# A change to a kernel

A Trainium2 kernel in Tile. Each change is traced through the code before it is run; then its result is given, and at the end why.

## The inputs

From the reference program:

~~~python
D_MODEL = 1024
BATCH = 1
SEQ = 256
DEPTH = 1
CHUNK = 64
Q_BLOCK = 128
ATT_WIDTH = D_MODEL // 2
ATT_HEAD_DIM = 64
ATT_HEADS = ATT_WIDTH // (2 * ATT_HEAD_DIM)
LRU_WIDTH = D_MODEL - ATT_WIDTH
LRU_BLOCKS = 8
LRU_BLOCK_DIM = LRU_WIDTH // LRU_BLOCKS
LRU_C = 8.0
CONV_WIDTH = 4
IN_COLS = 3 * ATT_WIDTH + 2 * LRU_WIDTH
N_EXPERTS = 32
TOP_K = 4
D_EXPERT = D_MODEL
SWIGLU_LIMIT = 7.0
SWIGLU_ALPHA = 1.702
EXPERT_BLOCK = 256
ALPHA = (2.0 * DEPTH) ** 0.25
BETA = (8.0 * DEPTH) ** -0.25
LN_EPS = 1e-5
SUBLN_EPS = 1e-5
kernel_name = "hybrid_diffattn_rglru_moe_deepnorm"
~~~

The reference program's inputs, by name, type and shape:

~~~text
x: float32 [1, 256, 1024]
ln0_g: float32 [1024]
ln0_b: float32 [1024]
w_in: float32 [1, 1024, 2560]
conv_w: float32 [1, 4, 512]
conv_b: float32 [1, 512]
w_rg_a: float32 [1, 8, 64, 64]
b_rg_a: float32 [1, 8, 64]
w_rg_x: float32 [1, 8, 64, 64]
b_rg_x: float32 [1, 8, 64]
lru_lambda: float32 [1, 512]
lam_q1: float32 [1, 64]
lam_k1: float32 [1, 64]
lam_q2: float32 [1, 64]
lam_k2: float32 [1, 64]
subln_g: float32 [1, 128]
w_out: float32 [1, 1024, 1024]
ln1_g: float32 [1, 1024]
ln1_b: float32 [1, 1024]
w_router: float32 [1, 1024, 32]
b_router: float32 [1, 32]
w_gu: float32 [1, 32, 1024, 2048]
b_gu: float32 [1, 32, 2048]
w_down: float32 [1, 32, 1024, 1024]
b_down: float32 [1, 32, 1024]
ln2_g: float32 [1, 1024]
ln2_b: float32 [1, 1024]
~~~

## The kernel

This version passes the check below. Parts that the changes do not touch are left out, as marked.

~~~python
import math
from contextlib import ExitStack
import concourse.bass as bass
import concourse.tile as tile
from concourse import mybir
from concourse._compat import with_exitstack
from concourse.masks import make_identity
F32 = mybir.dt.float32
F32R = mybir.dt.float32r
I32 = mybir.dt.int32
AF = mybir.ActivationFunctionType
OP = mybir.AluOpType
AX = mybir.AxisListType
ENG = mybir.EngineType
P = 128
D = 1024
T = 256
NT = T // P
KT = D // P
H = 4
NE = 32
CAP = 64
OCAP = 32
NX = 15
FIXED = 4
WIDE = 12
ALPHA = 2.0 ** 0.25
EPS = 1e-5
LAM_INIT = 0.8 - 0.6 * math.exp(-0.0)
BIG = 1e30
BIGGEST = 3.4028234663852886e38
NW1 = 6
LATE = 21
NPRE = 4
SLOTS = (0, 0, 0, 0, 2, 1, 0, 4, 0, 5)
NH = 6
NU = 4
FIN = (10, 12)
WARM = 9
SB = 4
LOP = ((0, 2, 3), (1, 3), (1, 3), (0, 1, 3), (0, 1, 2, 3), (0, 2), (1,))
RING = 1024
TKW = dict(schedule_with_timeline_sim=True)
GROUPS = [[e, e + 1] for e in range(0, NE, 2)]
@with_exitstack
def trunk(ctx, tc, x, ln0_g, ln0_b, w_in, conv_w, conv_b, w_rg_a, b_rg_a, w_rg_x, b_rg_x,
          lru_lambda, lam_q1, lam_k1, lam_q2, lam_k2, subln_g, w_out, ln1_g, ln1_b,
          w_router, b_router, w_gu, b_gu, w_down, b_down, ln2_g, ln2_b, out):
    nc = tc.nc
    ctx.enter_context(tc.manual_schedule(engines={ENG.PE, ENG.SP}))
    V, A, PE, G, SP = nc.vector, nc.scalar, nc.tensor, nc.gpsimd, nc.sync
    PSUM = bass.MemoryType.PSUM
    keep = ctx.enter_context(tc.tile_pool(name="keep", bufs=1))
    wpool = ctx.enter_context(tc.tile_pool(name="wpool", bufs=NW1, reuse_waits="tile"))
    sb, sa, sr = ExitStack(), ExitStack(), ExitStack()
    pb = sb.enter_context(tc.tile_pool(name="pb", bufs=1, side="right"))
    pr = sr.enter_context(tc.tile_pool(name="pr", bufs=1, side="right"))
    pa = sa.enter_context(tc.tile_pool(name="pa", bufs=1))
    s1p, s2p = ExitStack(), ExitStack()
    psp = s1p.enter_context(tc.tile_pool(name="psp", bufs=4, space=PSUM, side="right"))
    pss = s2p.enter_context(tc.tile_pool(name="pss", bufs=2, space=PSUM))
    wpool2 = []
    def f32(ap):
        return ap.bitcast(F32)
    def ps1(name):
        return psp.tile([P, 512], F32, tag="ps", name=name)
    def ps2(name):
        return pss.tile([P, 2, 512], F32, tag="sc", name=name)
    acc = [keep.tile([P, D], F32, name=f"acc{t}") for t in range(NT)]
    def kunit(t, name, shape=(P, D)):
        return keep.tile(list(shape), F32, tag=f"K{t}", name=name)
    def unit(tag, name, shape=(P, 4, T), dtype=F32):
        return pa.tile(list(shape), dtype, tag=tag, name=name)
    def wtile(name, pool=0):
        return (wpool, *wpool2)[pool].tile([P, 4096], F32, tag=f"w{pool}", name=name)
    def load_in(c, parts=1, between=()):
        src = w_in[0][:, c * 512:(c + 1) * 512].rearrange("(j p) n -> p j n", p=P)
        ws = []
        ww = wtile(f"win{c}").rearrange("p (h j n) -> p h j n", h=2, j=4)
        for h in range(2):
            w = ww[:, h]
            n = 4 // parts
            for i in range(0, 4, n):
                SP.dma_start(w[:, i:i + n], src[:, 4 * h + i:4 * h + i + n])
            ws.append(w)
            for dst, src_s in between if h == 0 else ():
                SP.dma_start(dst, src_s)
        return ws
    def load_out(c):
        ws = []
        ww = wtile(f"wout{c}").rearrange("p (h j n) -> p h j n", h=2, j=2)
        for h in range(2):
            w = ww[:, h]
            o = c * 512 + h * 256
            SP.dma_start(w, w_out[0][o:o + 256, :].rearrange("(j p) n -> p j n", p=P))
            ws.append(w)
        return ws
    def in_pair(c, jp):
        return win[c][jp // 2][:, 2 * (jp % 2):2 * (jp % 2) + 2]
    tmps = [pa.tile([P, 2, T], F32, tag="s", bufs=SB, name=f"xn{k2}") for k2 in range(SB)]
    wg = unit("W", "wg", (P, 2, 4, P))
    kT = unit("U1", "kT")
    qT = unit("U3", "qT")
    xo = unit("xo", "xo", (P, KT, T), F32R)
    lnb = [unit("A", "g0b", (P, D)), unit("B", "b0b", (P, D))]
    xc = unit("U4", "xc")
    xl = unit("U2", "xl", (P, 4, T + 3))
    distm = pa.tile([P, 384], F32, name="distm")
    lamt = pa.tile([1, 6, 64], F32, tag="s", bufs=SB, name="lamt")
    lamr, lam2 = lamt[:, 0:4], lamt[:, 4:6]
    rows_d = pa.tile([16, P], F32, tag="rows", name="rows_d")
    rows_c = pa.tile([32, P], F32, tag="rows", name="rows_c")
    rows_1 = keep.tile([16, P], F32, name="rows_1")
    row_s = pa.tile([1, P], F32, name="row_s")
    xf = x.rearrange("b (t p) d -> p (b t) d", p=P)
    xt = [kunit(t, f"x{t}") for t in range(NT)]
    for t in range(NT):
        for n in range(2):
            SP.dma_start(xt[t][:, n * 512:(n + 1) * 512], xf[:, t, n * 512:(n + 1) * 512])
    for i, r in enumerate((ln0_g, ln0_b)):
        SP.dma_start(rows_d[8 * i:8 * i + 8, :], r.rearrange("(k c) -> k c", c=P))
    win, wout = {}, {}
    win[0] = load_in(0, 2)
    lams4 = [(lamr[:, i, :], l) for i, l in enumerate((lam_q1, lam_k1, lam_q2, lam_k2))]
    win[1] = load_in(1)
    for dst, src in ((rows_c[0:16, :], conv_w[0].rearrange("w (b c) -> (w b) c", c=P)),
                     (rows_c[16:20, :], conv_b.rearrange("o (b c) -> (o b) c", c=P)),
                     (rows_c[20:24, :], b_rg_a[0].rearrange("(b two) d -> b (two d)", two=2)),
                     (rows_c[24:28, :], b_rg_x[0].rearrange("(b two) d -> b (two d)", two=2)),
                     (rows_c[28:32, :], lru_lambda.rearrange("o (b c) -> (o b) c", c=P))):
        SP.dma_start(dst, src)
    G.memset(wg, 0.0)
    wgs = [(wg[g * 64:(g + 1) * 64, i, :, g * 64:(g + 1) * 64],
            w[0].rearrange("(b two) c d -> two c b d", two=2)[g])
           for i, w in enumerate((w_rg_a, w_rg_x)) for g in range(2)]
    win[3] = load_in(3, between=lams4 + wgs)
    for i, r in enumerate((ln1_g, ln1_b)):
        SP.dma_start(rows_1[8 * i:8 * i + 8, :], r[0].rearrange("(k c) -> k c", c=P))
    SP.dma_start(row_s, subln_g)
    win[2] = load_in(2)
    win[4] = load_in(4)
    wout[0] = load_out(0)
    wr = pb.tile([P, KT, NE], F32, name="wr")
    SP.dma_start(wr.rearrange("p (d j) e -> p d (j e)", j=2), w_router[0].rearrange("(d p j) e -> p d (j e)", p=P, j=2))
    br = pb.tile([1, NE], F32, name="br")
    SP.dma_start(br, b_router)
    bgu = pa.tile([P, 2, 512], F32, tag="atto", name="bgu")
    bgs = [keep.tile([P, 512], F32R, name=f"bgu{i}") for i in range(2)]
    for b in range(2):
        for i in range(4):
            q = 2 * (i % 2) + b
            SP.dma_start(bgu[i * 32:(i + 1) * 32, b], b_gu[0][:, q * 512:(q + 1) * 512])
    wout[1] = load_out(1)
    nchunk = [0]
    W = {}
    seq = [(e, h) for e in range(NE - 2) for h in range(NH)]
    seq += [(NE - 2 + i // NU, i % NU) for i in range(2 * NU)]
    seq += [(e, h) for e in (NE - 2, NE - 1) for h in range(NU, NH)]
    def by_register(ex):
        return (w_gu[0][bass.ds(ex, 1)].rearrange("o (d p j) n -> p (o d) (j n)", p=P, j=2),
                w_down[0][bass.ds(ex, 1)].rearrange("o (g b p j) n -> p (o g) b (j n)", g=2, p=P, j=2))
    rows = {}
    def rows_of(e):
        if e not in rows:
            if e < FIXED:
                rows[e] = (w_gu[0, e].rearrange("(d p j) n -> p d (j n)", p=P, j=2),
                           w_down[0, e].rearrange("(g b p j) n -> p g b (j n)", g=2, p=P, j=2))
            else:
                rows[e] = by_register(nc.values_load(who[0][0:1, e:e + 1], engines=[ENG.SP], min_val=0, max_val=NE - 1))
        return rows[e]
    who = []
    def load_chunk():
        i = nchunk[0]
        nchunk[0] += 1
        e, h = seq[i]
        w = wtile(f"we{e}_{h}", SLOTS[i % len(SLOTS)])
        gu, down = rows_of(e)
        if h < NU:
            SP.dma_start(w, gu[:, h])
            for j in range(2):
                W[e, 2 * h + j] = w[:, j * 2 * D:(j + 1) * 2 * D]
            return
        for g in range(2):
            s = down[:, g, h - NU]
            c = KT + 2 * (h - NU) + g
            W[e, c] = w[:, g * 2 * D:(g + 1) * 2 * D]
            for q in (slice(0, D), slice(D, 2 * D)) if (i, g) == (len(seq) - 1, 1) else (slice(0, 2 * D),):
                SP.dma_start(W[e, c][:, q], s[:, q])
    def w_dn(e, m, j, c0, n):
        return W[e, KT + m % 2 * 2 + m // 2][:, j * D + c0:j * D + c0 + n]
    for _ in range(NPRE):
        load_chunk()
    ident = keep.tile([P, P], F32, name="ident")
    make_identity(nc, ident)
    warm = keep.tile([P, 1], F32, name="warm")
    eps_t = keep.tile([P, 1], F32, name="eps_t")
    V.memset(eps_t, EPS)
    zero_t = keep.tile([P, 1], F32, name="zero_t")
    V.memset(zero_t, 0.0)
    A.activation(warm, eps_t, AF.Sqrt)
    ones = keep.tile([P, P], F32, name="ones")
    G.memset(ones, 1.0)
    G.iota(distm[:, 0:128], pattern=[[-1, 128]], base=0, channel_multiplier=1,
           allow_small_or_imprecise_dtypes=True)
    G.iota(distm[:, 128:384], pattern=[[-1, 256]], base=128, channel_multiplier=1,
           allow_small_or_imprecise_dtypes=True)
    before = pb.tile([P, P], F32, name="before")
    G.memset(before, 1.0)
    G.affine_select(out=before, in_=before, pattern=[[1, P]], compare_op=OP.is_gt, fill=0.0,
                    base=0, channel_multiplier=-1)
    iota2 = keep.tile([P, 2, CAP], F32, name="iota2")
    G.iota(iota2, pattern=[[0, 2], [1, CAP]], base=1, channel_multiplier=0,
           allow_small_or_imprecise_dtypes=True)
    sq = {}
    def ln_var(st, name, pool):
        mv = pool.tile([P, 2], F32, tag="mv", bufs=2, name=f"mv_{name}")
        V.bn_aggr(mv, st)
        rs = pool.tile([P, 1], F32, tag="rs", bufs=2, name=f"rs_{name}")
        sq[name] = A.activation(rs, mv[:, 1:2], AF.Sqrt, bias=eps_t, scale=1.0)
        return mv, rs
    def ln_finish(st, name, pool):
        mv, rs = ln_var(st, name, pool)
        V.reciprocal(rs, rs)
        return mv, rs
    def split(hi, src, lo, eng=None, act=True):
        if act:
            A.activation(hi, src, AF.Copy)
        else:
            V.tensor_copy(hi, src)
        return (eng or V).tensor_sub(lo, src, f32(hi))
    def bcast_row(ps, rows, j, start=True, stop=True):
        PE.matmul(ps, ident[:16, j:j + 1].to_broadcast([16, P]), rows, start=start, stop=stop, skip_group_check=True)
    def pairs(ap):
        return ap.rearrange("p (d q j) -> p d j q", q=P, j=2)
    def small_transpose(dst, src, ps, rows):
        PE.matmul(ps[:, :rows], src, ident[:rows, :rows], start=True, stop=True)
        V.tensor_copy(dst, ps[:, :rows])
    def pieces(name):
        return [pr.tile([P, 1024], F32R, tag=tag, bufs=n, name=f"{tag}{name}") for tag, n in (("hi", 4), ("lo", 3))]
    halves = {}
    def f32hi(c, jp):
        halves[c, jp] = [t.rearrange("p (j n) -> p j n", j=2) for t in pieces(f"{c}_{jp}")]
        return halves[c, jp][0]
    def split_lo(c, jp):
        hi, lo = halves[c, jp]
        (G if jp in LOP[c] else V).tensor_sub(lo, in_pair(c, jp), f32(hi))
    def split_in(c):
        last = None
        for jp in range(4):
            hi, lo = [t.rearrange("p (j n) -> p j n", j=2) for t in pieces(f"{c}_{jp}")]
            i = split(hi, in_pair(c, jp), lo, G if jp in LOP[c] else V)
            halves[c, jp] = hi, lo
            if jp not in LOP[c]:
                last = i
        return last
    def split_out(c):
        for j in range(4):
            if (c, j) == (1, 3):
                hi = pr.tile([P, 1024], F32R, tag="hi", bufs=4, name="hio1_3")
                lo = keep.tile([P, D], F32R, tag="K1", name="loo1_3")
            else:
                hi, lo = pieces(f"o{c}_{j}")
            split(hi, wout[c][j // 2][:, j % 2], lo, G if j in LOP[5 + c] else V)
            halves[5 + c, j] = hi, lo
    lps = [ps2(f"lnb{i}") for i in range(2)]
    wps = [lps[1][:, i] for i in range(2)]
    def busy(n, ps=None):
        for i in range(n):
            PE.matmul(wps[0][:, :P] if ps is None else ps, ident, ident, start=True, stop=True)
    busy(WARM)
    gb = pa.tile([P, 2, KT], F32, name="gb")
    hold = pr.tile([P, 1024], F32R, tag="hi", bufs=4, name="hold")
    V.memset(f32(hold[:, 0:1]), 0.0)
    xh = pr.tile([P, KT, T], F32R, tag="xh", name="xh")
    pst = [psp.tile([P, 2, T], F32, tag="ps", name=f"xT{k2}") for k2 in range(4)]
    st0 = [pa.tile([P, 2, 6], F32, tag="st", bufs=2, name=f"st0_{t}") for t in range(NT)]
    def stats(t, h):
        V.bn_stats(st0[t][:, h], xt[t][:, h * 512:(h + 1) * 512])
    def rows_n(t, mv, rs):
        V.tensor_scalar(xt[t], xt[t], mv[:, 0:1], rs, op0=OP.subtract, op1=OP.mult)
        for k in range(KT):
            PE.transpose(pst[k // 2][:, k % 2, t * P:(t + 1) * P], xt[t][:, k * P:(k + 1) * P], ident)
    def lnb_rows(i, ks):
        for k in ks:
            bcast_row(lps[i][:, k // 4, k % 4 * P:(k % 4 + 1) * P], rows_d, i * KT + k, k % 4 == 0)
    def scaled(k2):
        tmp = tmps[k2]
        for j in range(2):
            k = 2 * k2 + j
            if k2 % 2 == 0:
                A.activation(tmp[:, j], pst[k2][:, j], AF.Identity, bias=gb[:, 1, k:k + 1], scale=gb[:, 0, k:k + 1])
            else:
                V.tensor_scalar(tmp[:, j], pst[k2][:, j], gb[:, 0, k:k + 1], gb[:, 1, k:k + 1],
                                op0=OP.mult, op1=OP.add)
        if k2 % 2 == 0:
            A.activation(xh[:, 2 * k2:2 * k2 + 2], tmp, AF.Copy)
        else:
            V.tensor_copy(xh[:, 2 * k2:2 * k2 + 2], tmp)
    def rest(k2):
        sl = slice(2 * k2, 2 * k2 + 2)
        return V.tensor_sub(xo[:, sl], tmps[k2], f32(xh[:, sl]))
    with tc.manual_schedule(engines={ENG.DVE, ENG.Activation}):
        stats(0, 0)
        stats(0, 1)
        mv0, rs0 = ln_var(st0[0], "ln0_0", pa)
        stats(1, 0)
        V.reciprocal(rs0, rs0)
        rows_n(0, mv0, rs0)
        stats(1, 1)
        mv1, rs1 = ln_var(st0[1], "ln0_1", pa)
        PE.matmul(wps[1][:, :16], rows_d, ident[:16, :16], start=True, stop=True)
        lnb_rows(0, range(4))
        A.activation(gb.rearrange("p r k -> p (r k)"), wps[1][:, :16], AF.Copy)
        A.activation(f32hi(0, 0), in_pair(0, 0), AF.Copy)
        V.reciprocal(rs1, rs1)
        rows_n(1, mv1, rs1)
        lnb_rows(0, range(4, 8))
        lnb_rows(1, range(8))
        split_lo(0, 0)
        A.activation(f32hi(0, 1), in_pair(0, 1), AF.Copy)
        scaled(1)
        scaled(0)
        rest(0)
        split_lo(0, 1)
        rest(1)
        A.activation(f32hi(0, 2), in_pair(0, 2), AF.Copy)
        split_lo(0, 2)
        scaled(3)
        scaled(2)
        rest(2)
        ln_xo = rest(3)
        ln_hi = A.activation(f32hi(0, 3), in_pair(0, 3), AF.Copy)
        split_lo(0, 3)
    def passes(c, jp, j, k, m):
        hi, lo = halves[c, jp]
        ms = slice(m * P, (m + 1) * P)
        return (hi[:, j, ms], xh[:, k]), (hi[:, j, ms], xo[:, k]), (lo[:, j, ms], xh[:, k])
    def proj(c, ps, ks, ms=(0, 1, 2, 3)):
        for k in ks:
            for m in ms:
                for i, (a, b) in enumerate(passes(c, k // 2, k % 2, k, m)):
                    PE.matmul(ps[m // 2][:, m % 2], a, b, start=k == 0 and m % 2 == 0 and i == 0,
                              stop=k == KT - 1 and i == 2, skip_group_check=True)
    def pj(c):
        return [psp.tile([P, 2, T], F32, tag="ps", name=f"pj{c}_{h}") for h in range(2)]
    with tc.issue_after(ln_hi.ins):
        for i in range(2):
            A.activation(lnb[i].rearrange("p (a b) -> p a b", a=2), lps[i], AF.Copy)
    ps = pj(0)
    proj(0, ps, range(KT))
    for h in range(2):
        A.activation(qT[:, 2 * h:2 * h + 2], ps[h], AF.Copy, scale=0.125)
    lo1 = split_in(1)
    ps = pj(1)
    proj(1, ps, range(KT))
    for h in range(2):
        A.activation(kT[:, 2 * h:2 * h + 2], ps[h], AF.Copy)
    with tc.issue_after(lo1.ins):
        for t in range(NT):
            for n in range(2):
                ns = slice(n * 512, (n + 1) * 512)
                V.tensor_mul(acc[t][:, ns], xt[t][:, ns], lnb[0][:, ns])
                V.tensor_add(acc[t][:, ns], acc[t][:, ns], lnb[1][:, ns])
    lams = pa.tile([1, 2], F32, name="lams")
    lam1 = pa.tile([1, 1], F32, name="lam1")
    lam = pa.tile([P, 1], F32, name="lam")
    with tc.issue_after(ln_xo.ins):
        V.tensor_mul(lam2, lamr[:, 0::2, :], lamr[:, 1::2, :])
    V.tensor_reduce(lams, lam2, axis=AX.X, op=OP.add)
    A.activation(lams, lams, AF.Exp)
    V.tensor_sub(lam1, lams[:, 0:1], lams[:, 1:2])
    V.tensor_scalar(lam1, lam1, LAM_INIT, None, op0=OP.add)
    ps = ps2("ps_lam")[:, 0]
    PE.matmul(ps[:, 0:1], ones[0:1, :], lam1, start=True, stop=True)
    V.tensor_copy(lam, ps[:, 0:1])
    V.scalar_tensor_tensor(distm, distm, -1.0, distm, op0=OP.mult, op1=OP.max)
    G.memset(distm[0:64, 64:128], BIG)
    G.memset(distm[0:64, 320:384], BIG)
    sm = {}
    cols = (slice(0, 128), slice(128, 384))
    def scores(h):
        sc = ps2(f"sc{h}")
        for qt in range(NT):
            for m in range(2):
                ms = slice(m * 64, (m + 1) * 64)
                PE.matmul(sc[:, m, qt * P:qt * 256 + P], qT[ms, h, qt * P:(qt + 1) * P],
                          kT[ms, h, :P * (qt + 1)], start=True, stop=True)
        s = pa.tile([P, 2, 384], F32, tag="s", bufs=SB, name=f"s{h}")
        sm[h] = s
        V.scalar_tensor_tensor(s, distm[:, None, :].to_broadcast([P, 2, 384]), -(2.0 ** (-8.0 * (h + 1) / H)),
                               sc[:, :, :384], op0=OP.mult, op1=OP.add)
        mx = pa.tile([P, 2, 2], F32, tag="mx", bufs=2, name=f"mx{h}")
        zs = pa.tile([P, 2, 2], F32, tag="zs", bufs=2, name=f"zs{h}")
        for qt in range(NT):
            V.tensor_reduce(mx[:, qt], s[:, :, cols[qt]], axis=AX.X, op=OP.max, negate=True)
        for qt in range(NT):
            for m in range(2):
                sm["exp"] = A.activation(s[:, m, cols[qt]], s[:, m, cols[qt]], AF.Exp, bias=mx[:, qt, m:m + 1],
                                         scale=1.0, accum_out=zs[:, qt, m:m + 1])
        V.reciprocal(zs, zs)
        V.tensor_scalar(zs[:, :, 1], zs[:, :, 1], lam, None, op0=OP.mult)
        for qt in range(NT):
            V.tensor_scalar(s[:, 1, cols[qt]], s[:, 1, cols[qt]], zs[:, qt, 1:2], None, op0=OP.mult)
            V.scalar_tensor_tensor(s[:, 0, cols[qt]], s[:, 0, cols[qt]], zs[:, qt, 0:1], s[:, 1, cols[qt]],
                                   op0=OP.mult, op1=OP.subtract)
    split_in(3)
    V.memset(xl[:, :, 0:3], 0.0)
    xps = pj(3)
    proj(3, xps, range(0, 1))
    scores(0)
    scores(1)
    proj(3, xps, range(1, 3))
    pc = pa.tile([P, 8, 4], F32, name="pc")
    small_transpose(pc.rearrange("p r b -> p (r b)"), rows_c, ps1("pc_ps"), 32)
    scores(2)
    proj(3, xps, range(3, 5))
    scores(3)
    proj(3, xps, range(5, 8))
    for h in range(2):
        A.activation(xl[:, 2 * h:2 * h + 2, 3:], xps[h], AF.Copy)
    split_in(2)
    for b in range(4):
        V.tensor_scalar(xc[:, b], xl[:, b, 3:3 + T], pc[:, 3, b:b + 1], pc[:, 4, b:b + 1], op0=OP.mult, op1=OP.add)
        for w in range(3):
            V.scalar_tensor_tensor(xc[:, b], xl[:, b, w:w + T], pc[:, w, b:b + 1], xc[:, b],
                                   op0=OP.mult, op1=OP.add)
    csp = pa.tile([P, 4], F32, name="csp")
    e1 = pa.tile([P, 4], F32, name="e1")
    s1 = pa.tile([P, 4], F32, name="s1")
    z1 = pa.tile([P, 4], F32, name="z1")
    h1 = pa.tile([P, 4], F32, name="h1")
    ncsp = pa.tile([P, 4], F32, name="ncsp")
    V.scalar_tensor_tensor(e1, pc[:, 7], -1.0, pc[:, 7], op0=OP.mult, op1=OP.max)
    A.activation(e1, e1, AF.Exp, scale=-1.0)
    G.tensor_scalar(s1, e1, 2.0, None, op0=OP.add)
    V.reciprocal(s1, s1)
    G.tensor_mul(s1, s1, e1)
    G.tensor_mul(z1, s1, s1)
    G.memset(h1, 1.0 / 17)
    for n in (15, 13, 11, 9, 7, 5, 3, 1):
        G.tensor_mul(h1, h1, z1)
        G.tensor_scalar(h1, h1, 1.0 / n, None, op0=OP.add)
    G.tensor_mul(h1, h1, s1)
    G.tensor_scalar(h1, h1, 2.0, None, op0=OP.mult)
    G.tensor_scalar(csp, pc[:, 7], -1.0, 0.0, op0=OP.mult, op1=OP.max)
    G.tensor_add(csp, csp, h1)
    G.tensor_scalar(ncsp, csp, 8.0, None, op0=OP.mult)
    G.tensor_scalar(csp, csp, -8.0, None, op0=OP.mult)
    v_sb = unit("U2", "v_sb", (P, NT, 512))
    vps = [ps1(f"v{t}") for t in range(NT)]
    def values(ks):
        for k in ks:
            hi, lo = halves[2, k // 2]
            for t in range(NT):
                ts = slice(t * P, (t + 1) * P)
                for i, (a, b) in enumerate(((xh[:, k, ts], hi[:, k % 2]), (xo[:, k, ts], hi[:, k % 2]),
                                            (xh[:, k, ts], lo[:, k % 2]))):
                    PE.matmul(vps[t], a, b, start=k == 0 and i == 0, stop=k == KT - 1 and i == 2)
    def weights_t(h):
        ps = ps1(f"aT{h}")
        for i in range(3):
            PE.transpose(ps[:, i * P:(i + 1) * P], sm[h][:, 0, i * P:(i + 1) * P], ident)
        A.activation(sm[h][:, 1], ps[:, :384], AF.Copy)
    r_t = unit("A", "r_t")
    i_t = unit("B", "i_t")
    values((0, 1))
    weights_t(0)
    weights_t(1)
    values((2, 3))
    weights_t(2)
    values((4, 5))
    weights_t(3)
    for which, dst, bi in ((0, r_t, 5), (1, i_t, 6)):
        for h in range(2):
            ps = psp.tile([P, 2, T], F32, tag="ps", name=f"gate{which}_{h}")
            for m in range(2):
                PE.matmul(ps[:, m], wg[:, which, 2 * h + m], xc[:, 2 * h + m], start=True, stop=True)
            for m in range(2):
                b = 2 * h + m
                with tc.issue_after(sm["exp"].ins):
                    sig = A.activation(dst[:, b], ps[:, m], AF.Sigmoid, bias=pc[:, bi, b:b + 1])
        values((6 + which,))
    for t in range(NT):
        v_out = V.tensor_copy(v_sb[:, t], vps[t])
    split_in(4)
    th = kunit(0, "th", (P, 4, T))
    a2 = kunit(1, "a2", (P, 4, T))
    V.tensor_mul(i_t, i_t, xc)
    with tc.issue_after(sig.ins):
        for b in range(4):
            A.activation(th[:, b], r_t[:, b], AF.Tanh, scale=ncsp[:, b:b + 1])
        for b in range(4):
            aexp = A.activation(r_t[:, b], r_t[:, b], AF.Exp, scale=csp[:, b:b + 1])
    V.tensor_mul(a2, r_t, r_t)
    V.scalar_tensor_tensor(th, a2, 1.0, th, op0=OP.add, op1=OP.mult)
    with tc.issue_after(v_out.ins):
        for b in range(2):
            V.tensor_copy(bgs[b], bgu[:, b])
            V.tensor_sub(bgs[b][64:128, :], bgu[64:128, b], f32(bgs[b][64:128, :]))
    two = keep.tile([P, 64], F32, name="two")
    G.tensor_add(two, ident[:, 0:64], ident[:, 64:128])
    gps = pj(4)
    proj(4, gps, range(0, 2))
    gsub = pa.tile([P, 1], F32, name="gsub")
    gb1 = keep.tile([P, 2, KT], F32, name="gb1")
    ps = ps1("gb1_ps")
    small_transpose(gsub, row_s, ps, 1)
    V.tensor_scalar(gsub, gsub, 1.0 - LAM_INIT, None, op0=OP.mult)
    ps = ps1("gb1_ps")
    for j in range(2):
        for h in range(2):
            PE.matmul(ps[h * 64:(h + 1) * 64, 8 * j:8 * j + 8], rows_1.rearrange("r (q j) -> r j q", j=2)[:, j],
                      ident[:16, :16].rearrange("r (d h) -> r h d", h=2)[:, h], start=True, stop=True)
    V.tensor_copy(gb1.rearrange("p r (d j) -> p j (r d)", j=2), ps[:, :16].rearrange("p (j q) -> p j q", j=2))
    on = unit("U2", "on", (P, NT, H, P))
    ms = pa.tile([P, NT, H], F32, name="ms")
    op = [ps2(f"op{qt}")[:, 0].rearrange("p (h c) -> p h c", h=H) for qt in range(NT)]
    for qt in range(NT):
        for h in range(H):
            for kt in range(qt + 1):
                PE.matmul(op[qt][:, h], sm[h][:, 1, (qt + kt) * P:(qt + kt + 1) * P], v_sb[:, kt, h * P:(h + 1) * P],
                          start=kt == 0, stop=kt == qt, skip_group_check=True)
    with tc.issue_after(aexp.ins):
        for qt in range(NT):
            for h in range(H):
                A.activation(on[:, qt, h], op[qt][:, h], AF.Square, accum_out=ms[:, qt, h:h + 1])
        msq = A.activation(ms, ms, AF.Sqrt, bias=eps_t, scale=1.0 / 128)
    V.reciprocal(ms, ms)
    for qt in range(NT):
        for h in range(H):
            V.tensor_scalar(on[:, qt, h], op[qt][:, h], ms[:, qt, h:h + 1], None, op0=OP.mult)
    with tc.issue_after(msq.ins):
        A.activation(th, th, AF.Sqrt)
    proj(4, gps, range(2, 6))
    wrg = pb.tile([P, KT, NE], F32, name="wrg")
    wrb = pb.tile([P, KT, NE], F32, name="wrb")
    wsum = pb.tile([P, 2, NE], F32, name="wsum")
    cwb = pb.tile([P, 2, NE], F32, name="cwb")
    G.tensor_mul(wrg, wr, gb1[:, 0, :, None].to_broadcast([P, KT, NE]))
    G.tensor_mul(wrb, wr, gb1[:, 1, :, None].to_broadcast([P, KT, NE]))
    V.tensor_reduce(wsum[:, 0], wrg.rearrange("p k e -> p e k"), axis=AX.X, op=OP.add)
    V.tensor_reduce(wsum[:, 1], wrb.rearrange("p k e -> p e k"), axis=AX.X, op=OP.add)
    atth = pa.tile([P, 4, T], F32R, tag="atth", name="atth")
    atto = pa.tile([P, 4, T], F32R, tag="atto", name="atto")
    for hh in range(2):
        atp = ps2(f"atp{hh}")[:, 0].rearrange("p (h t) -> p h t", h=2)
        for h in range(2):
            for qt in range(NT):
                PE.transpose(atp[:, h, qt * P:(qt + 1) * P], on[:, qt, 2 * hh + h], ident)
        hs = slice(2 * hh, 2 * hh + 2)
# ... lines 551 to 557 left out
    split_out(0)
    proj(4, gps, range(6, 8), (0, 1))
    proj(4, gps, range(6, 8), (2, 3))
    gl = kunit(1, "gl", (P, 4, T))
    rech = unit("A", "rech", dtype=F32R)
# ... lines 563 to 570 left out
    ps = ps2("cw_ps")[:, 0]
# ... lines 572 to 575 left out
    def out_mm(t, n, h, o, hl, first, last):
        ts, ns = slice(t * P, (t + 1) * P), slice(n * 512, (n + 1) * 512)
        for i, (a, b) in enumerate(((h[:, ts], hl[0][:, ns]), (o[:, ts], hl[0][:, ns]), (h[:, ts], hl[1][:, ns]))):
            PE.matmul(mix[t][n], a, b, start=first and i == 0, stop=last and i == 2)
# ... lines 580 to 583 left out
    def out_rec(t, n, js=range(4)):
        for j in js:
            out_mm(t, n, rech[:, j], reco[:, j], halves[6, j], False, j == 3)
    pgu, begun, picks = [], {}, {}
    sgu, smc = ExitStack(), ExitStack()
    def open_pgu():
        pgu.append(sgu.enter_context(tc.tile_pool(name="pgu", bufs=3, space=PSUM, reuse_waits="tile")))
    swapped = {}
    def at_place(name, e):
        if e >= FIXED:
            return swapped[name]
        return {"pos": posm, "gate": gate, "two": two.rearrange("p (g c) -> p g c", g=2)}[name]
    def begin_gu(e, bs=range(2), pk=None):
        ps = begun.setdefault(e, {})
        if not ps:
            picks[e] = keep.tile([P, 2, CAP], F32R, tag="pick", bufs=2, name=f"pick{e}")
            src = pk[:, :, None] if pk is not None else at_place("two", e)[:, :, e:e + 1]
            A.activation(picks[e], src.to_broadcast([P, 2, CAP]), AF.Copy)
        for b in bs:
            ps[b] = pgu[-1].tile([P, 512], F32, tag="gu", name=f"h{e}_{b}")
            PE.matmul(ps[b], picks[e].rearrange("p g w -> p (g w)"), bgs[b], start=True, stop=False,
                      skip_group_check=True)
    def hint(label, cond):
        tc.mark_branch_hint_location(label, cond, [ENG.PE])
    n1 = [kunit(t, f"n1_{t}") for t in range(NT)]
    rT = pr.tile([P, KT, T], F32, tag="xh", name="rT")
    sel = keep.tile([P, NT, NE], F32, name="sel")
    gate = keep.tile([P, NT, NE], F32, name="gate")
    posm = keep.tile([P, NT, NE], F32, name="posm")
    st1 = [pb.tile([P, 2, 6], F32, tag="st", bufs=2, name=f"st1_{t}") for t in range(NT)]
    def residual(t, n):
        ns = slice(n * 512, (n + 1) * 512)
        V.scalar_tensor_tensor(acc[t][:, ns], acc[t][:, ns], ALPHA, mix[t][n], op0=OP.mult, op1=OP.add)
        V.bn_stats(st1[t][:, n], acc[t][:, ns])
    def rows_t(t, n):
        ps = ps2(f"rT{t}_{n}")[:, 0] if t == 0 else ps1(f"rT{t}_{n}")
        for j in range(4):
            k = n * 4 + j
            PE.transpose(ps[:, j * P:(j + 1) * P], pairs(acc[t])[:, k // 2, k % 2], ident)
        return A.activation(rT[:, n * 4:n * 4 + 4, t * P:(t + 1) * P], ps.rearrange("p (j n) -> p j n", j=4), AF.Copy)
    def logits(t, ps, ks=range(KT)):
        for k in ks:
            PE.matmul(ps, rT[:, k, t * P:(t + 1) * P], wrg[:, k], start=k == 0, stop=k == KT - 1)
    def small(tag, t, n):
        return pb.tile([P, n], F32, tag=tag, bufs=2, name=f"{tag}{t}")
    L, rem = [], []
    def top4(t, ps, mv, rs):
        nm, lb = small("nm", t, 1), small("lb", t, NE)
        m, z = small("m8", t, 8), small("z", t, NE + 4)
        l, r = keep.tile([P, NE + 4], F32, name=f"L{t}"), keep.tile([P, 2], F32, name=f"rem{t}")
# ... lines 634 to 645 left out
    def normal(t, mv, rs, nm=None):
        if nm is None:
            V.tensor_scalar(n1[t], acc[t], mv[:, 0:1], rs, op0=OP.subtract, op1=OP.mult)
        else:
            A.activation(n1[t], acc[t], AF.Identity, bias=nm, scale=rs)
        G.memset(acc[t], 0.0)
# ... lines 652 to 676 left out
    def hot_tile(es, n, tag):
        return keep.tile([P, NT, n], F32, tag=f"S{tag}", name=f"S{es[0]}")
    def hot_rows(S, t, width, pm, eng):
        for i in range(S.shape[-1] // width):
            last = eng.tensor_scalar(S[:, t, i * width:(i + 1) * width], iota2[:, 0, 0:width], pm[:, t, i:i + 1],
                                     None, op0=OP.is_equal)
        return last
    def gather(es, width, pm, eng, tag):
        S = hot_tile(es, len(es) * width, tag)
        for t in range(NT):
            hot_rows(S, t, width, pm, eng)
        return S, [], tag
    def gather_ps(S, ps, k, t, start):
        n = S.shape[-1]
        PE.matmul(ps[:, (k % 4) * n:(k % 4 + 1) * n], pairs(n1[t])[:, k // 2, k % 2], S[:, t],
                  start=start, stop=t == NT - 1, skip_group_check=True)
    def gather_out(S, xg, ps, k):
        n = S.shape[-1]
        o, s = xg[:, k % 4], ps[:, (k % 4) * n:(k % 4 + 1) * n]
        g, b = gb1[:, 0, k:k + 1], gb1[:, 1, k:k + 1]
        if k >= 4:
            V.tensor_scalar(o, s, g, b, op0=OP.mult, op1=OP.add)
        else:
            A.activation(o, s, AF.Identity, bias=b, scale=g)
    def gather_tile(S, tag, half):
        return wk.tile([P, 4, S.shape[-1]], F32, tag=f"xg{tag}", bufs=2 if tag == "o" else 3, name=f"xg{half}")
    def gather_mm(S, xg, tag, half):
        xg.append(gather_tile(S, tag, half))
        ps = mc("xg_ps")
        ks = range(half * 4, half * 4 + 4)
        for k in ks:
            for t in range(NT):
                gather_ps(S, ps, k, t, t == 0)
        for k in ks:
            gather_out(S, xg[half], ps, k)
# ... lines 712 to 714 left out
    px = spx.enter_context(tc.tile_pool(name="px", bufs=1, space=PSUM, reuse_waits="tile"))
    xps = [px.tile([P, 512], F32, name="xg_ps0")] + [ps1("xg_ps1")] * 3
    S0 = hot_tile(GROUPS[0], 2 * CAP, "g")
    def placed(t):
        V.scalar_tensor_tensor(posm[:, t], pos[t], 1.0, sel[:, t], op0=OP.add, op1=OP.mult)
        return hot_rows(S0, t, CAP, posm, V)
# ... lines 721 to 731 left out
    cnt = keep.tile([P, NE], F32, name="cnt")
# ... lines 733 to 737 left out
    wk = loop.enter_context(tc.tile_pool(name="wk", bufs=2, side="right", reuse_waits="tile"))
# ... lines 739 to 745 left out
    for i in range(5):
        wpool2.append(ctx.enter_context(tc.tile_pool(name=f"wpool{i + 2}", bufs=1, reuse_waits="tile")))
        if i == 2:
            bd = wpool2[2].tile([P, 2 * D], F32, name="bd")
# ... lines 750 to 755 left out
    pdn = loop.enter_context(tc.tile_pool(name="pdn", bufs=1, space=PSUM, reuse_waits="tile", side="right"))
    pmc = [smc.enter_context(tc.tile_pool(name="pmc", bufs=3, space=PSUM, reuse_waits="tile", side="right"))]
    def mc(name):
        return pmc[-1].tile([P, 512], F32, tag="gu", name=name)
    def gu_mm(e, xg, o, mid=None):
        if e not in begun or len(begun[e]) < 2:
            begin_gu(e, [b for b in range(2) if b not in begun.get(e, {})])
        ps = begun.pop(e)
        order = [(k, b) for k in range(KT - 2) for b in range(2)]
        order += [(k, b) for b in range(2) for k in range(KT - 2, KT)]
        for i, (k, b) in enumerate(order):
            if mid:
                mid(i)
            for g in range(2):
                c0 = g * D + b * 512
                PE.matmul(ps[b][g * CAP:(g + 1) * CAP], xg[k // 4][:, k % 4, o:o + CAP],
                          W[e, k][:, c0:c0 + 512],
                          start=False, stop=k == KT - 1, skip_group_check=True)
        return ps
    def swiglu(e, ps, b, g):
        ns = slice(b * 256, (b + 1) * 256)
        l = wk.tile([P, 256], F32, tag="l", name=f"l{e}")
        s = wk.tile([P, 256], F32, tag="sg", name=f"sg{e}")
        V.tensor_scalar(g[:, ns], ps[b][:, 0::2], 7.0, None, op0=OP.min)
        A.activation(s, g[:, ns], AF.Sigmoid, scale=1.702)
        V.tensor_scalar(l, ps[b][:, 1::2], 7.0, -7.0, op0=OP.min, op1=OP.max)
        V.scalar_tensor_tensor(l, l, 1.0, g[:, ns], op0=OP.add, op1=OP.mult)
        V.tensor_mul(g[:, ns], l, s)
    def act_t(e, g, b, at):
        ps = mc(f"actT_ps{e}")
        gj = g[:, b * 256:(b + 1) * 256].rearrange("p (u j) -> p j u", j=2)
        for j in range(2):
            PE.transpose(ps[:, j * P:(j + 1) * P], gj[:, j], ident)
        A.activation(at, ps[:, :2 * P].rearrange("p (c n) -> p c n", c=2), AF.Copy)
    def gtile(e):
        return wk.tile([P, 512], F32, tag="g", bufs=1, name=f"g{e}")
    def down_mm(e, at, ps, c):
        b, g = c // 2, c % 2
        for j in range(2):
            for n in range(2):
                gs = slice((n + e) % 2 * CAP, (n + e) % 2 * CAP + CAP)
                PE.matmul(ps[n][gs], at[:, 2 * b + j, g * CAP:(g + 1) * CAP], w_dn(e, 2 * g + b, j, n * 512, 512),
                          start=c + j == 0, stop=c + j == 4, skip_group_check=True)
    def dtiles(e):
        return [pdn.tile([P, 512], F32, tag=f"dn{n}", name=f"y{e}_{n}") for n in range(2)]
    def ytile(e, n):
        return wk.tile([P, 512], F32, tag=f"y{n}", bufs=1, name=f"ysb{e}_{n}")
    def gate_rows(e):
        sg = wk.tile([P, NT, 3 * CAP], F32, tag="sgate", bufs=1, name=f"sgate{e}")
        for i in range(3):
            for t in range(NT):
                o = e + i % 2
                G.tensor_scalar(sg[:, t, i * CAP:(i + 1) * CAP], iota2[:, 0], at_place("pos", e)[:, t, o:o + 1],
                                at_place("gate", e)[:, t, o:o + 1], op0=OP.is_equal, op1=OP.mult)
        return sg
    def gate_t(e, sg):
        ps = mc(f"gt_ps{e}").rearrange("p (n t) -> p n t", n=2)
        for n in range(2):
            for t in range(NT):
                PE.transpose(ps[:, n, t * P:(t + 1) * P], sg[:, t, n * CAP:n * CAP + P], ident)
        gt = wk.tile([P, 2, T], F32, tag="gtT", bufs=1, name=f"gtT{e}")
        A.activation(gt, ps, AF.Copy)
        return gt
    def combine(t, n, y, gt, pp):
        PE.matmul(pp, gt[:, n, t * P:(t + 1) * P], y, start=True, stop=True)
        ns = slice(n * 512, (n + 1) * 512)
        V.tensor_add(acc[t][:, ns], acc[t][:, ns], pp)
    star = wk.tile([P, NE], F32, tag="star", bufs=1, name="star")
    start = wk.tile([P, NE], F32, tag="start", bufs=1, name="start")
    upto = wk.tile([P, NE], F32, tag="upto", bufs=1, name="upto")
    posx = wk.tile([P, NT, NE], F32, tag="posx", bufs=1, name="posx")
    todo_x = wk.tile([1, NX + 1], I32, tag="todo_x", bufs=1, name="todo_x")
    def plan():
        def tmp(n=1):
            return wk.tile([P, n, NE], F32, tag="l", bufs=2, name="tmp")
        m8 = wk.tile([P, 8], F32, tag="mx", bufs=1, name="m8")
# ... lines 832 to 838 left out
        lst = wk.tile([1, NE + 1], F32, tag="pm", name="lst")
# ... lines 840 to 848 left out
        who.append(wk.tile([1, NE + 1], I32, tag="who", bufs=1, name="who"))
        V.tensor_copy(who[0], lst)
        sw = star[:, None, :].to_broadcast([P, 2, NE])
        for name in ("pos", "gate", "two"):
            src = at_place(name, 0)
            dst = swapped[name] = wk.tile([P, 2, NE], F32, tag=f"{name}_s", bufs=1, name=f"{name}_s")
# ... lines 855 to 861 left out
    def plan_rest():
        xs = wk.tile([P, NE], F32, tag="sg", name="xs")
        past = wk.tile([P, NE], F32, tag="l", bufs=2, name="past")
# ... lines 865 to 874 left out
        le = wk.tile([1, NX, NE], F32, tag="l", bufs=2, name="le")
        lst = wk.tile([1, NX + 1], F32, tag="pm", name="lst")
# ... lines 877 to 882 left out
    def extra(i):
        key = f"x{i}"
        gu, down = by_register(nc.values_load(todo_x[0:1, i + 1:i + 2], engines=[ENG.SP], min_val=0, max_val=NE - 1))
        for h in range(NH):
# ... lines 887 to 892 left out
            else:
                for g in range(2):
                    c = KT + 2 * (h - NU) + g
                    W[key, c] = w[:, g * 2 * D:(g + 1) * 2 * D]
                    SP.dma_start(W[key, c], down[:, g, h - NU])
        m = wk.tile([P, NE], F32, tag="mx", bufs=1, name=f"m{key}")
        V.tensor_scalar(m, upto, float(i), None, op0=OP.is_gt)
        V.scalar_tensor_tensor(m, start, float(i), m, op0=OP.is_le, op1=OP.mult)
        pm, gm = [wk.tile([P, NT], F32, tag=tag, bufs=1, name=f"{tag}{key}") for tag in ("pmx", "gmx")]
        for dst, src in ((pm, posx), (gm, gate)):
            tmp = wk.tile([P, NT, NE], F32, tag="l", bufs=2, name=f"t{key}")
# ... lines 904 to 906 left out
        tmp = wk.tile([P, 2, NE], F32, tag="l", bufs=2, name=f"p{key}")
        pk = wk.tile([P, 2], F32, tag="pkx", bufs=1, name=f"pk{key}")
        V.tensor_mul(tmp, two.rearrange("p (g c) -> p g c", g=2), m[:, None, :].to_broadcast([P, 2, NE]))
        V.tensor_reduce(pk, tmp, axis=AX.X, op=OP.add)
        S = hot_tile([key], 2 * CAP, "g")[:, :, :CAP]
        sg = wk.tile([P, NT, 2 * CAP], F32, tag="sg", bufs=2, name=f"sgate{key}")
# ... lines 913 to 926 left out
        ps = mc(f"gt_ps{key}")
        for t in range(NT):
            PE.transpose(ps[:, t * P:(t + 1) * P], sg[:, t], ident)
        gt = wk.tile([P, T], F32, tag="gto", bufs=1, name=f"gtT{key}")
# ... lines 931 to 936 left out
        at = wk.tile([P, 4, P], F32, tag="actT", bufs=1, name=f"actT{key}")
        for b in range(2):
            act_t(key, g, b, at[:, 2 * b:2 * b + 2])
        ps = mc(f"y{key}")
# ... lines 941 to 954 left out
    def at_wide(label, *parts):
        with tc.If(wide["n"] > CAP, preferred_fallthrough_block=True, label=label):
            for part in parts:
                part()
    def wide_begin():
        e = WIDE
        pm = wk.tile([P, NT, 1], F32, tag="pm", name="pmw")
# ... lines 962 to 965 left out
        sg = wk.tile([P, NT, P], F32, tag="sg", name="sgatew")
# ... lines 967 to 971 left out
        ps = mc("gtw_ps")
        for t in range(NT):
            PE.transpose(ps[:, t * P:(t + 1) * P], sg[:, t], ident)
        gt = wk.tile([P, T], F32, tag="gto", bufs=1, name="gtTw")
        A.activation(gt, ps[:, :T], AF.Copy)
        pick = wk.tile([P, 2, P], F32R, tag="l", name="pickw")
# ... lines 978 to 984 left out
    def wide_mm(d):
        for k in (2 * d, 2 * d + 1):
            for g in range(P // OCAP):
                PE.matmul(wide["h"][g * OCAP:(g + 1) * OCAP], wide["xg"][k // 4][:, k % 4], W[WIDE, k][:, g * 512:(g + 1) * 512],
                          start=False, stop=k == KT - 1, skip_group_check=True)
    def wide_act():
        wide["g"] = wk.tile([P, 256], F32, tag="go", bufs=1, name="gw")
        swiglu("w", [wide["h"]], 0, wide["g"])
    def wide_down():
        ng, n = P // OCAP, 256
        ao = wk.tile([P, 2, P], F32, tag="l", name="actTw")
        act_t("w", wide["g"], 0, ao)
        ps = mc("yw_ps")
        for k in range(KT):
            for g in range(ng):
                m, j = k // 2, k % 2
                PE.matmul(ps[g * OCAP:(g + 1) * OCAP, :n], ao[:, j, m * OCAP:(m + 1) * OCAP],
                          w_dn(WIDE, m, j, g * n, n), start=k == 0, stop=k == KT - 1, skip_group_check=True)
        y = wk.tile([P, n], F32, tag="l", name="yw")
        A.activation(y, ps[:, :n], AF.Copy)
# ... lines 1005 to 1012 left out
    def extras(n, i=0):
        with tc.If(n > i, preferred_fallthrough_block=True, label=f"extra{i}"):
            extra(i)
            if i < NX - 1:
                extras(n, i + 1)
    where = {e: (i, j) for i, g in enumerate(GROUPS) for j, e in enumerate(g)}
    xgs = {0: (S0, [xg0], "g")}
    def need(i, eng, half):
        if i < len(GROUPS):
            es = GROUPS[i]
            if i not in xgs:
                xgs[i] = gather(es, CAP, at_place("pos", es[0])[:, :, es[0]:es[-1] + 1], eng, "g")
            gather_mm(*xgs[i], half)
    def start_acc(n):
        w = bd
        ns = slice(n * 512, (n + 1) * 512)
        gT = wk.tile([NE + 1, T], F32, tag="l", name=f"gT{n}")
        ps = mc(f"gT{n}")
# ... lines 1031 to 1050 left out
    def ahead(e, h):
        while nchunk[0] < min(len(seq), NH * e + h + len(SLOTS)):
            load_chunk()
    def first(e, mid=None):
        gi, gj = where[e]
        ps = gu_mm(e, xgs[gi][1], gj * CAP, mid)
        ahead(e, NU)
        g = gtile(e)
        for b in range(2):
            swiglu(e, ps, b, g)
        return g
    def finish(t):
        if pend:
            for n in range(2):
                combine(t, n, pend[0][n], pend[1], mc(f"cb{e}_{n}"))
    pend = None
    for e in range(NE - 1):
# ... lines 1068 to 1085 left out
        at = wk.tile([P, 4, P], F32, tag="actT", bufs=1, name=f"actT{e}")
# ... lines 1087 to 1108 left out
    pgu.append(loop.enter_context(tc.tile_pool(name="pend", bufs=2, space=PSUM, reuse_waits="tile")))
    pmc.append(pgu[-1])
    pfin = loop.enter_context(tc.tile_pool(name="pfin", bufs=1, space=PSUM, reuse_waits="tile"))
    fps = [[pfin.tile([P, 512], F32, tag=f"fin{t}_{n}", name=f"fin{t}_{n}") for n in range(2)] for t in range(NT)]
    def fin(t, a, b, ns=range(2), start=False, stop=False):
        for n in ns:
            PE.matmul(fps[t][n], a if a is ident else a[:, n, t * P:(t + 1) * P],
                      b[n] if a is not ident else b[:, n * 512:(n + 1) * 512],
                      start=start, stop=stop, skip_group_check=True)
# ... lines 1118 to 1126 left out
    at2 = wk.tile([P, 4, P], F32, tag="xgg", bufs=3, name=f"actT{e}")
# ... lines 1128 to 1136 left out
    of = out.rearrange("b (t p) d -> p (b t) d", p=P)
# ... lines 1138 to 1146 left out
    st2 = [wk.tile([P, 2, 6], F32, tag="st2", name=f"st2_{t}") for t in range(NT)]
    def scaled_rows(t, n):
        ns = slice(n * 512, (n + 1) * 512)
        mv, rs = ln2[t]
        V.scalar_tensor_tensor(acc[t][:, ns], fps[t][n], mv[:, 0:1], lnc[0][:, ns], op0=OP.subtract, op1=OP.mult)
        V.scalar_tensor_tensor(acc[t][:, ns], acc[t][:, ns], rs, lnc[1][:, ns], op0=OP.mult, op1=OP.add)
    with tc.manual_schedule(engines={ENG.DVE, ENG.Activation}):
# ... lines 1154 to 1163 left out
        nm = wk.tile([P, 1], F32, bufs=1, name="nm")
# ... lines 1165 to 1179 left out
_INS = ['x', 'ln0_g', 'ln0_b', 'w_in', 'conv_w', 'conv_b', 'w_rg_a', 'b_rg_a', 'w_rg_x', 'b_rg_x',
        'lru_lambda', 'lam_q1', 'lam_k1', 'lam_q2', 'lam_k2', 'subln_g', 'w_out', 'ln1_g', 'ln1_b',
        'w_router', 'b_router', 'w_gu', 'b_gu', 'w_down', 'b_down', 'ln2_g', 'ln2_b']
_OUTS = [((1, 256, 1024), 'float32')]
def kernel(**inputs):
# ... lines 1185 to 1191 left out
    for name in _INS:
        a = _np.ascontiguousarray(inputs[name])
        arrays[f"in_{name}_dram"] = a
        args.append(nc.dram_tensor(f"in_{name}_dram", a.shape, _mybir.dt.from_np(a.dtype), kind="ExternalInput").ap())
    for i, (shape, dtype) in enumerate(_OUTS):
        dt = _mybir.dt.from_np(_np.dtype(dtype))
        args.append(nc.dram_tensor(f"out_{i}_dram", shape, dt, kind="ExternalOutput").ap())
# ... lines 1199 to 1203 left out
~~~

## The check

Each version is built for the chip and then run in the instruction-level simulator with its race detector on. The run must end, and the outputs must be finite and agree with the reference within bounds. A version can fail by a data race, a semaphore race, a deadlock, NaN or inf, wrong values, a read of memory that it has not written, or a refusal by the build. The simulator fills memory that was never written with NaN and refuses most reads of bytes that still belong to an earlier tile. Tile gives a tile its slot at its first write; tiles of one tag take their slots in the order in which the code first writes them, while other ready work may be reordered; a deadlock over slots is found when the kernel is built.

## Change 1, to the kernel above

~~~diff
--- before.py
+++ after.py
@@ -38,7 +38,7 @@
 FIN = (10, 12)
 WARM = 9
 SB = 4
-LOP = ((0, 2, 3), (1, 3), (1, 3), (0, 1, 3), (0, 1, 2, 3), (0, 2), (1,))
+LOP = ((3,), (1, 3), (1, 3), (0, 1, 3), (0, 1, 2, 3), (0, 2), (1,))
 RING = 1024
 TKW = dict(schedule_with_timeline_sim=True)
 GROUPS = [[e, e + 1] for e in range(0, NE, 2)]
@@ -315,7 +315,6 @@
         V.reciprocal(rs1, rs1)
         rows_n(1, mv1, rs1)
         lnb_rows(0, range(4, 8))
-        lnb_rows(1, range(8))
         split_lo(0, 0)
         A.activation(f32hi(0, 1), in_pair(0, 1), AF.Copy)
         scaled(1)
@@ -343,11 +342,14 @@
                               stop=k == KT - 1 and i == 2, skip_group_check=True)
     def pj(c):
         return [psp.tile([P, 2, T], F32, tag="ps", name=f"pj{c}_{h}") for h in range(2)]
+    ps = pj(0)
+    for k2 in range(4):
+        proj(0, ps, (2 * k2, 2 * k2 + 1))
+        if k2 < 2:
+            lnb_rows(1, range(4 * k2, 4 * k2 + 4))
     with tc.issue_after(ln_hi.ins):
         for i in range(2):
             A.activation(lnb[i].rearrange("p (a b) -> p a b", a=2), lps[i], AF.Copy)
-    ps = pj(0)
-    proj(0, ps, range(KT))
     for h in range(2):
         A.activation(qT[:, 2 * h:2 * h + 2], ps[h], AF.Copy, scale=0.125)
     lo1 = split_in(1)
~~~

### Trace

1. The diff, hunk by hunk.
 - `LOP[0]` goes from `(0, 2, 3)` to `(3,)`: `split_lo(0, 0)` and `split_lo(0, 2)` move from GpSimd to VectorE. Tags `hi` (4 slots) and `lo` (3) are touched.
 - `lnb_rows(1, range(8))` leaves the LN0 block. It reads `rows_d` and writes both banks of `lps[1]`.
 - `pj(0)` and `proj(0, …)` move ahead of the `lnb` copies and run in four pairs of k. `lnb_rows(1, 0..3)` follows k = 0,1 and `lnb_rows(1, 4..7)` follows k = 2,3.

2. VectorE subtractions. Does `split_lo(0, 0)` on VectorE stall on something later? It reads `in_pair(0, 0)` and `hi(0,0)`; ScalarE writes `hi` in `f32hi(0, 0)`, before the reciprocal of `rs1` in code, with no need of this subtraction. `split_lo(0, 2)` needs `f32hi(0, 2)`, which ScalarE reaches after `scaled(0)`. That call needs `gb` and `pst[0]`, both earlier. All operands are SBUF, legal for VectorE. The engine order has no cycle.

3. Slots of `hi` and `lo`. `hold` takes one `hi` slot and has only its memset, so hi(0,0), (0,1), (0,2) fill the other three and hi(0,3) takes `hold`'s. lo(0,0), (0,1), (0,2) fill three; lo(0,3) waits for PE to finish k = 0,1. Those matmuls need only pair 0. The fourth subtraction stays on GpSimd by `LOP[0] = (3,)`, so VectorE does not wait there.

4. PSUM. Does interleaving disturb an accumulation? `bcast_row` gets `start` at `k % 4 == 0`: k = 0 opens bank 0 of `lps[1]`, k = 1..3 write disjoint columns; k = 4 opens bank 1. `proj` writes two `psp` tiles. The Trainium skill's PSUM page confines a `first_mm` clear to one bank and the quadrants written, so the groups stay apart. The `gb` read of `wps[1]` precedes k = 4 in code and Tile tracks it. The `lnb` copies still follow all of `lnb_rows(1)` in code. Values are unchanged.

5. Lifetime of `rows_d`. `rows_d` and `rows_c` are both `pa.tile(…, tag="rows")`, and `pa` has `bufs=1`: one slot. `rows_d` is first written by SP loads after the x loads. Then SP issues `load_in(0, 2)`, `load_in(1)` and the five loads into `rows_c`. SP is in `manual_schedule(engines={ENG.PE, ENG.SP})`, so its instructions keep code order. The first `rows_c` load must wait until every reader of `rows_d` is finished. The last reader was `lnb_rows(1, range(8))`, before any `scaled`; it is now `lnb_rows(1, 4..7)`, which PE, also in code order, reaches after `proj` of k = 0..3.

6. Can PE reach it? k = 0,1 read `xh[:, 0:2]` and `xo[:, 0:2]`, written by `scaled(0)` and `rest(0)`; k = 2,3 need `scaled(1)` and `rest(1)`. `win[0]` is loaded ahead of `rows_c`, so weights are no obstacle. What is left is the slots that `scaled` writes: `tmps[k2]`, tag `s`, `bufs=SB` = 4.

7. Tag `s`. `lamt` is also tag `s`. In code it is first written by the `lams4` loads inside `load_in(3, between=lams4 + wgs)`, ahead of every `scaled`. The `tile()` calls for `tmps` come earlier, but a slot is given at the first write. The order of first writes is therefore `lamt`, `tmps[1]`, `tmps[0]`, `tmps[3]`, `tmps[2]`. Four slots are free, yet `tmps[1]` may not be first written until `lamt` has been.

8. Closing the chain. The `lamt` loads stand on SP behind the `rows_c` loads. So:
 - `scaled(1)` waits for `lamt`'s first write;
 - `lamt` waits on SP for `rows_c`;
 - `rows_c` waits for the release of `rows_d`;
 - `rows_d` waits for `lnb_rows(1, 4..7)`;
 - PE waits there behind `proj` k = 0..3, which needs `scaled(0)` and `scaled(1)`.

 That is a cycle. Even the first half of `lnb_rows(1)` sits behind k = 0,1, which need `scaled(0)`. Before the change, `lnb_rows(1)` needed only `rows_d`, `ident` and the earlier transposes, so the `rows` slot came free before any `tmps` write.

9. Escapes. Could SP pass `rows_c`? Its order is fixed by hand. Could `rows_c` take another slot? `bufs=1` rules it out. Could `tmps` overtake `lamt`? First writes of one tag keep code order. None opens the cycle.

10. Weighing. Engines, PSUM groups and `hi`/`lo` slots close cleanly. The cycle through tags `rows` and `s` holds on every schedule, and is met during the build's slot allocation, before any value is computed. The forecast is a deadlock.

Verdict before the run: it deadlocks (chance of passing: 5 in 100).

### Result

The version deadlocked.

~~~text
DeadlockException: Deadlock detected!
Tile pick2_1716 (needed by I-1717, InstActivation from kernel.py::603) is waiting for a slot of tag 'pick' of pool 'keep' (bufs=2); all of that tag's slots are held by pick0_1316, pick1_1553.
Tile rows_c_95 (needed by I-114, InstDMACopy from kernel.py::131) is waiting for a slot of tag 'rows' of pool 'pa' (bufs=1); all of that tag's slots are held by rows_d_94.
If the tiles on a line above must be live at the same time, raise bufs= for their tag or give some of them another tag.
  line 1201, in kernel: with _tile.TileContext(nc, **TKW) as tc:
~~~

## Trying a fix

Step 8 found this fault. The message's second line confirms it: `rows_c_95`, needed by I-114, waits for the sole `rows` slot (`bufs=1`) held by `rows_d_94`. The `pick2_1716` line is likely PE's later work stuck behind it. A separate slot for `rows_d` breaks the cycle.

~~~diff
--- before.py
+++ after.py
@@ -109,5 +109,5 @@
     lamt = pa.tile([1, 6, 64], F32, tag="s", bufs=SB, name="lamt")
     lamr, lam2 = lamt[:, 0:4], lamt[:, 4:6]
-    rows_d = pa.tile([16, P], F32, tag="rows", name="rows_d")
+    rows_d = pa.tile([16, P], F32, tag="atth", name="rows_d")
     rows_c = pa.tile([32, P], F32, tag="rows", name="rows_c")
     rows_1 = keep.tile([16, P], F32, name="rows_1")
~~~

`rows_c` gets its slot at once, so SP reaches the `lamt` loads without waiting for `lnb_rows(1)`. Tag `atth` is sized by a 4096-byte-per-partition tile that is needed only after attention, long after the last read of `rows_d`, so no space is added. The interleaving and `LOP` stay as changed. What remains is a second fault hidden by the first, or an early use of `atth` in left-out lines, which seems unlikely. Chance of passing: 88 in 100.

The patched version passed the check.

The run bears out the cycle: with `rows_d` under tag `atth` the build ends and the check passes, though the patched version was not run on a chip. The line on `rows_c_95` is the third of the message, not the second; it is the second of the two that name a waiting tile. The patch cures the fault and keeps all of the change. What it adds is a wait of `atth`'s later tile for `rows_d`'s last reads, long past. The code shows another place: the `lams4` loads could go ahead of the `rows_c` loads, at the price of SP still waiting there.

## Why change 1 failed

The rule that decides the case is Tile's: tiles of one tag are first written in code order, and a one-slot tag passes to its next tile only after the last use of the previous one. In the passing kernel, `lnb_rows(1, range(8))` before `split_lo(0, 0)` let `rows_d` go before any `scaled`. The build ends with the scheduling error, so no program exists.

The trace in hindsight. Steps 5 to 8 decided it. Step 6, "What is left is the slots that `scaled` writes": false, since `pj(0)` also needs two of the four `ps` slots, all held by the four `pst` tiles until `scaled` reads them; this adds a second dependence on the same calls. Step 8, "`lnb_rows(1)` needed only `rows_d`, `ident` and the earlier transposes": false, since k = 4 to 7 overwrite `wps[1]` and also wait for the `gb` activation to read it. Step 3, "Those matmuls need only pair 0": false, since the matmuls of k = 0 write both tiles of `pj(0)`, whose two `ps` slots come free only when `scaled(1)` and `scaled(0)` have read `pst[1]` and `pst[0]`. None of the three alters the cycle. The patched version keeps `LOP[0] = (3,)` and the interleaving, so its pass bears out the rest of steps 2 to 4 under the check. The link through tag `s` rests on the stated first-write order, not on a printed line of the message.

To carry over. When a read is moved later on an engine kept in code order, find the tile that takes its tile's slot next. Check whether the work now ahead of the read needs that next tile, or anything that must come after its first write: an instruction behind it on an engine kept in code order, or a first write of another shared tag.
